# A third seven-product K pair in the feed-forward down projections, with its own sum tiles and a new unit order

A Trainium2 kernel in Tile, reviewed for correctness before it was run.

## The reference

~~~python
import math
import jax, jax.numpy as jnp
from jax import lax
import numpy as np
D_MODEL = 2048
BATCH = 1
SEQ = 256
DEPTH = 2
HEAD_DIM = 128
SGU_GROUPS = 8
SGU_CHUNK = 128
SGU_WIDTH = SGU_GROUPS * HEAD_DIM
NSA_HEADS = 8
NSA_KV_GROUPS = 2
NSA_REP = NSA_HEADS // NSA_KV_GROUPS
NSA_WIDTH = NSA_HEADS * HEAD_DIM
KV_WIDTH = NSA_KV_GROUPS * HEAD_DIM
CMP_LEN = 32
CMP_STRIDE = 16
SLC_LEN = 64
SLC_TOP_N = 16
WINDOW = 512
Q_BLOCK = 128
N_BRANCH = 3
FORCE_SCORE = 1e9
EVEN_IN_WIDTH = 2 * SGU_WIDTH + NSA_WIDTH + 6 * KV_WIDTH + N_BRANCH * NSA_HEADS
EVEN_MIX_WIDTH = SGU_WIDTH + NSA_WIDTH
CONV_WIDTH = D_MODEL
CONV_K = 3
D_FF = -(-8 * D_MODEL // (3 * 256)) * 256
N_EVEN = (DEPTH + 1) // 2
N_ODD = DEPTH // 2
EPS = 1e-6
NEG = -1e30
kernel_name = 'hybrid_sgu_nsa_shortconv_trunk'
def rmsnorm(x, g):
    xf = x.astype(jnp.float32)
    y = xf * lax.rsqrt(jnp.mean(xf * xf, axis=-1, keepdims=True) + EPS)
    return (y * g.astype(jnp.float32)).astype(x.dtype)
def masked_softmax(s, mask):
    s = jnp.where(mask, s.astype(jnp.float32), NEG)
    m = jnp.max(s, axis=-1, keepdims=True)
    p = jnp.exp(s - m) * mask
    return p / jnp.maximum(jnp.sum(p, axis=-1, keepdims=True), 1e-30)
def alibi_slopes(n):
    return 2.0 ** (-8.0 * jnp.arange(1, n + 1, dtype=jnp.float32) / n)
def swiglu(h, w_gate, w_up, w_down):
    return (jax.nn.silu(h @ w_gate) * (h @ w_up)) @ w_down
def compress_blocks(kv, pe, w1, w2):
    b, s, g, d = kv.shape
    r = CMP_LEN // CMP_STRIDE
    n_cmp = s // CMP_STRIDE - (r - 1)
    chunks = kv.reshape(b, s // CMP_STRIDE, CMP_STRIDE, g, d)
    blocks = jnp.concatenate([chunks[:, j:j + n_cmp] for j in range(r)], axis=2)
    blocks = blocks + pe[None, None, :, None, :]
    hid = jax.nn.gelu(jnp.einsum('bnlgd,lde->bnge', blocks, w1))
    return jnp.einsum('bnge,ef->bngf', hid, w2)
def selection_importance(p_cmp, n_slc):
    r1 = SLC_LEN // CMP_STRIDE
    r2 = CMP_LEN // CMP_STRIDE
    n_cmp = p_cmp.shape[-1]
    pad = [(0, 0)] * (p_cmp.ndim - 1) + [(r2 - 1, r1 * n_slc - n_cmp)]
    pp = jnp.pad(p_cmp, pad)
    terms = []
    for m in range(r1):
        for n in range(r2):
            st = m - n + r2 - 1
            terms.append(pp[..., st: st + r1 * (n_slc - 1) + 1: r1])
    return jnp.sum(jnp.stack(terms, axis=0), axis=0)
def nsa_attention(q, k_cmp, v_cmp, k_slc, v_slc, k_win, v_win, gates):
    b, s, g, r, d = q.shape
    n_cmp = k_cmp.shape[1]
    n_slc = s // SLC_LEN
    top_n = min(SLC_TOP_N, n_slc)
    scale = d ** -0.5
    slopes = alibi_slopes(g * r).reshape(g, r)
    cmp_idx = jnp.arange(n_cmp)
    cmp_end = cmp_idx * CMP_STRIDE + CMP_LEN - 1
    cmp_mid = (cmp_idx * CMP_STRIDE).astype(jnp.float32) + (CMP_LEN - 1) / 2
    ks_blocks = k_slc.reshape(b, n_slc, SLC_LEN, g, d).transpose(0, 3, 1, 2, 4)
    vs_blocks = v_slc.reshape(b, n_slc, SLC_LEN, g, d).transpose(0, 3, 1, 2, 4)
    kw_pad = jnp.pad(k_win, ((0, 0), (WINDOW, 0), (0, 0), (0, 0)))
    vw_pad = jnp.pad(v_win, ((0, 0), (WINDOW, 0), (0, 0), (0, 0)))
    b_ix = jnp.arange(b)[:, None, None, None]
    g_ix = jnp.arange(g)[None, :, None, None]
    blk_ids = jnp.arange(n_slc)
    def one_block(qb):
        q0 = qb * Q_BLOCK
        t = q0 + jnp.arange(Q_BLOCK)
        tf = t.astype(jnp.float32)
        qblk = lax.dynamic_slice_in_dim(q, q0, Q_BLOCK, axis=1)
        gblk = lax.dynamic_slice_in_dim(gates, q0, Q_BLOCK, axis=1)
        s_c = jnp.einsum('bqgrd,bngd->bgrqn', qblk, k_cmp).astype(jnp.float32) * scale
        s_c = s_c - slopes[None, :, :, None, None] * (tf[:, None] - cmp_mid[None, :])
        p_c = masked_softmax(s_c, cmp_end[None, :] <= t[:, None])
        o_c = jnp.einsum('bgrqn,bngd->bqgrd', p_c.astype(v_cmp.dtype), v_cmp)
        imp = selection_importance(jnp.sum(p_c, axis=2), n_slc)
        cur = t // SLC_LEN
        causal = blk_ids[None, :] <= cur[:, None]
        forced = (blk_ids[None, :] == 0) | (blk_ids[None, :] == cur[:, None]) | (blk_ids[None, :] == cur[:, None] - 1)
        score = jnp.where(forced, FORCE_SCORE, jnp.where(causal, imp, -1.0))
        _, idx = lax.top_k(score, top_n)
        kg = ks_blocks[b_ix, g_ix, idx]
        vg = vs_blocks[b_ix, g_ix, idx]
        key_pos = idx[..., None] * SLC_LEN + jnp.arange(SLC_LEN)
        mask_s = key_pos <= t[None, None, :, None, None]
        dist = tf[None, None, :, None, None] - key_pos.astype(jnp.float32)
        s_s = jnp.einsum('bqgrd,bgqnld->bgrqnl', qblk, kg).astype(jnp.float32) * scale
        s_s = s_s - slopes[None, :, :, None, None, None] * dist[:, :, None]
        p_s = masked_softmax(s_s.reshape(b, g, r, Q_BLOCK, -1), mask_s.reshape(b, g, 1, Q_BLOCK, -1))
        o_s = jnp.einsum('bgrqnl,bgqnld->bqgrd', p_s.reshape(s_s.shape).astype(vg.dtype), vg)
        kw = lax.dynamic_slice_in_dim(kw_pad, q0, Q_BLOCK + WINDOW, axis=1)
        vw = lax.dynamic_slice_in_dim(vw_pad, q0, Q_BLOCK + WINDOW, axis=1)
        s_pos = q0 - WINDOW + jnp.arange(Q_BLOCK + WINDOW)
        rel = t[:, None] - s_pos[None, :]
        mask_w = (rel >= 0) & (rel < WINDOW) & (s_pos[None, :] >= 0)
        s_w = jnp.einsum('bqgrd,bkgd->bgrqk', qblk, kw).astype(jnp.float32) * scale
        s_w = s_w - slopes[None, :, :, None, None] * rel.astype(jnp.float32)
        p_w = masked_softmax(s_w, mask_w)
        o_w = jnp.einsum('bgrqk,bkgd->bqgrd', p_w.astype(vw.dtype), vw)
        return gblk[..., 0:1] * o_c + gblk[..., 1:2] * o_s + gblk[..., 2:3] * o_w
    out = lax.map(one_block, jnp.arange(s // Q_BLOCK))
    return out.transpose(1, 0, 2, 3, 4, 5).reshape(b, s, g * r * d)
def sgu_nsa_mixer(h, w_in, w_out, sgu_w, sgu_b, sgu_g,
                  cmp_pe_k, cmp_w1_k, cmp_w2_k, cmp_pe_v, cmp_w1_v, cmp_w2_v):
    b, s, _ = h.shape
    proj = h @ w_in
    sizes = [SGU_WIDTH, SGU_WIDTH, NSA_WIDTH] + [KV_WIDTH] * 6 + [N_BRANCH * NSA_HEADS]
    splits = np.cumsum(sizes)[:-1].tolist()
    u, v, q, kc, vc, ks, vs, kw, vw, gt = jnp.split(proj, splits, axis=-1)
    u = jax.nn.gelu(u)
    v = rmsnorm(jax.nn.gelu(v).reshape(b, s, SGU_GROUPS, HEAD_DIM), sgu_g)
    w_causal = sgu_w * jnp.tril(jnp.ones((SGU_CHUNK, SGU_CHUNK), sgu_w.dtype))
    v_ch = v.reshape(b, s // SGU_CHUNK, SGU_CHUNK, SGU_GROUPS, HEAD_DIM)
    s_gate = jnp.einsum('gtp,bnpgc->bntgc', w_causal, v_ch) + sgu_b.T[None, None, :, :, None]
    y_a = u * s_gate.reshape(b, s, SGU_WIDTH)
    kv_shape = lambda z: z.reshape(b, s, NSA_KV_GROUPS, HEAD_DIM)
    k_cmp = compress_blocks(kv_shape(kc), cmp_pe_k, cmp_w1_k, cmp_w2_k)
    v_cmp = compress_blocks(kv_shape(vc), cmp_pe_v, cmp_w1_v, cmp_w2_v)
    gates = jax.nn.sigmoid(gt.reshape(b, s, NSA_KV_GROUPS, NSA_REP, N_BRANCH))
    y_b = nsa_attention(q.reshape(b, s, NSA_KV_GROUPS, NSA_REP, HEAD_DIM), k_cmp, v_cmp,
                        kv_shape(ks), kv_shape(vs), kv_shape(kw), kv_shape(vw), gates)
    return jnp.concatenate([y_a, y_b], axis=-1) @ w_out
def short_conv_mixer(h, w_in, conv_w, w_out):
    bg, cg, z = jnp.split(h @ w_in, 3, axis=-1)
    z = cg * z
    zc = lax.conv_general_dilated(z, conv_w[:, None, :], window_strides=(1,),
                                  padding=[(CONV_K - 1, 0)],
                                  dimension_numbers=('NWC', 'WIO', 'NWC'),
                                  feature_group_count=CONV_WIDTH)
    return (bg * zc) @ w_out
def setup_inputs(seed: int = 0) -> dict:
    key = jax.random.key(seed)
    ks = jax.random.split(key, 24)
    nrm = lambda k, shape, fan_in: jax.random.normal(k, shape, jnp.float32) * fan_in ** -0.5
    gain = lambda k, shape: 1.0 + 0.1 * jax.random.normal(k, shape, jnp.float32)
    return {
        'x': jax.random.normal(ks[0], (BATCH, SEQ, D_MODEL), jnp.float32),
        'norm_mix': gain(ks[1], (DEPTH, D_MODEL)),
        'norm_ffn': gain(ks[2], (DEPTH, D_MODEL)),
        'norm_f': gain(ks[3], (D_MODEL,)),
        'w_in_ab': nrm(ks[4], (N_EVEN, D_MODEL, EVEN_IN_WIDTH), D_MODEL),
        'w_out_ab': nrm(ks[5], (N_EVEN, EVEN_MIX_WIDTH, D_MODEL), EVEN_MIX_WIDTH),
        'sgu_w': nrm(ks[6], (N_EVEN, SGU_GROUPS, SGU_CHUNK, SGU_CHUNK), SGU_CHUNK),
        'sgu_b': gain(ks[7], (N_EVEN, SGU_GROUPS, SGU_CHUNK)),
        'sgu_g': gain(ks[8], (N_EVEN, SGU_GROUPS, HEAD_DIM)),
        'cmp_pe_k': 0.1 * jax.random.normal(ks[9], (N_EVEN, CMP_LEN, HEAD_DIM), jnp.float32),
        'cmp_w1_k': nrm(ks[10], (N_EVEN, CMP_LEN, HEAD_DIM, HEAD_DIM), CMP_LEN * HEAD_DIM),
        'cmp_w2_k': nrm(ks[11], (N_EVEN, HEAD_DIM, HEAD_DIM), HEAD_DIM),
        'cmp_pe_v': 0.1 * jax.random.normal(ks[12], (N_EVEN, CMP_LEN, HEAD_DIM), jnp.float32),
        'cmp_w1_v': nrm(ks[13], (N_EVEN, CMP_LEN, HEAD_DIM, HEAD_DIM), CMP_LEN * HEAD_DIM),
        'cmp_w2_v': nrm(ks[14], (N_EVEN, HEAD_DIM, HEAD_DIM), HEAD_DIM),
        'w_in_c': nrm(ks[15], (N_ODD, D_MODEL, 3 * CONV_WIDTH), D_MODEL),
        'conv_w': nrm(ks[16], (N_ODD, CONV_K, CONV_WIDTH), CONV_K),
        'w_out_c': nrm(ks[17], (N_ODD, CONV_WIDTH, D_MODEL), CONV_WIDTH),
        'w_gate': nrm(ks[18], (DEPTH, D_MODEL, D_FF), D_MODEL),
        'w_up': nrm(ks[19], (DEPTH, D_MODEL, D_FF), D_MODEL),
        'w_down': nrm(ks[20], (DEPTH, D_FF, D_MODEL), D_FF),
    }
def reference(x, norm_mix, norm_ffn, norm_f, w_in_ab, w_out_ab, sgu_w, sgu_b, sgu_g,
              cmp_pe_k, cmp_w1_k, cmp_w2_k, cmp_pe_v, cmp_w1_v, cmp_w2_v,
              w_in_c, conv_w, w_out_c, w_gate, w_up, w_down):
    h = x
    for i in range(DEPTH):
        j = i // 2
        hn = rmsnorm(h, norm_mix[i])
        if i % 2 == 0:
            mix = sgu_nsa_mixer(hn, w_in_ab[j], w_out_ab[j], sgu_w[j], sgu_b[j], sgu_g[j],
                                cmp_pe_k[j], cmp_w1_k[j], cmp_w2_k[j],
                                cmp_pe_v[j], cmp_w1_v[j], cmp_w2_v[j])
        else:
            mix = short_conv_mixer(hn, w_in_c[j], conv_w[j], w_out_c[j])
        h = h + mix
        h = h + swiglu(rmsnorm(h, norm_ffn[i]), w_gate[i], w_up[i], w_down[i])
    return rmsnorm(h, norm_f)
_drawn_inputs = setup_inputs
def setup_inputs(seed=0):
    import zlib
    import numpy as np
    out = dict(_drawn_inputs(seed))
    spreads = {}
    factors = {'cmp_pe_k': 8.0}
    for name, (base, spread) in spreads.items():
        noise = np.random.default_rng([zlib.crc32(name.encode()), seed]).standard_normal(out[name].shape)
        drawn = base * np.exp(spread * noise) if base else spread * noise
        out[name] = __import__('jax').numpy.asarray(drawn.astype(out[name].dtype))
    for name, factor in factors.items():
        out[name] = (out[name] * factor).astype(out[name].dtype)
    return out
~~~

## The kernel before

This version passed the check below.

Parts that the change does not touch are left out, as marked.

~~~python
from contextlib import ExitStack
import concourse.bass as bass
import concourse.tile as tile
from concourse import mybir
from concourse.masks import make_identity
from concourse._compat import with_exitstack
F32 = mybir.dt.float32
BF16 = mybir.dt.bfloat16
F32R = mybir.dt.float32r
AF = mybir.ActivationFunctionType
ALU = mybir.AluOpType
AX = mybir.AxisListType
P = 128
S = 256
MT = 2
D = 2048
KT = D // P
DFF = 5632
FKT = DFF // P
NW = 512
EPS = 1e-6
HEADS = 8
GELU_A = 0.7978845608028654
GELU_B = 0.044715
NEG = -1e30
RAWS = 6
MORE = 2
TS = 2
LATE_PAD = 32
AHEAD = 3
PROBS, VALUES = 4, 6
PARTS = (4, 4, 3)
SUMS = {4: 0, 6: 1}
BANK = ((1, 3), (2, 7))
P1, P5, P6, P7 = FREE = (0, 4, 5, 6)
class Operand:
    def __init__(self, h=None, l=None, sh=None, sl=None):
        self.h, self.l, self.sh, self.sl = h, l, sh, sl
    def tile(self, kt, m):
        sl = slice(m * P, (m + 1) * P)
        return self.h[:, kt, sl], self.l[:, kt, sl]
    def sum(self, kp, i):
        return self.sh[:, SUMS[kp], i], self.sl[:, SUMS[kp], i]
class Stream:
    def __init__(self, nc, raws, parts, psum):
        self.nc, self.raws, self.psum = nc, raws, psum
        self.ring, self.slot = [(parts, i) for i in range(AHEAD + 1)], 0
        self.sums = None
        self.raw_plan, self.units = [], []
        self.raw, self.hl, self.home = {}, {}, {}
        self.loaded = self.split_to = 0
        self.free = [raws] * RAWS
        self.soon = {}
        self.hooks = {}
        self.at_unit = 0
        self.turn = 0
    def plan(self, ap):
        self.raw_plan.append(ap)
        return len(self.raw_plan) - 1
    def bank(self, key):
        return self.psum[key in FREE].tile([P, NW], F32, name="pm" if key in FREE else "pg")
    def widen(self, pool):
        self.ring.insert(self.slot, (pool, len(self.ring)))
        self.sums = pool
        self.free += [pool] * MORE
    def gemm(self, w, groups, n0, src, done, tail=0, between=None):
        chunk = {"ps": None, "done": done}
        for gi, g in enumerate(groups):
            k0, gk = g if isinstance(g, tuple) else (g, 4)
            for k in range(k0, k0 + gk, 2):
                ri = self.plan(w[k * P:(k + 2) * P, n0:n0 + NW].rearrange("(k p) n -> p k n", p=P))
                self.units.append({"raw": ri, "k0": k, "src": src, "chunk": chunk, "frees": 1, "first": gi == 0 and k == k0,
                                   "last": gi == len(groups) - 1 and k == k0 + gk - 2, "tail": 0})
            if between and gi < len(groups) - 1:
# ... lines 75 to 78 left out
    def block(self, ws, form, src, begun, summed, done):
# ... lines 80 to 83 left out
        for kp, seven in order:
            k0 = 2 * kp
            wk = [w[(kb + k0) * P:(kb + k0 + 2) * P, n0:n0 + NW].rearrange("(k p) n -> p k n", p=P) for w, kb, n0 in ws]
            def t(k, m, k0=k0):
                return lambda: src.tile(k0 + k, m)
            def s(i, kp=kp):
                return lambda: src.sum(kp, i)
            if not seven:
                for n in range(2):
                    queue["n"].append((wk[n], {"frees": 1, "mms": [(k, t(k, m), BANK[n][m]) for m in range(MT)
                                                                    for k in range(2)]}))
            else:
                queue["s"].append((wk, t, s))
                queue["s"].extend([None] * 3)
        for c in pattern.replace(" ", ""):
            item = queue[c].pop(0)
# ... lines 100 to 102 left out
            elif item:
                wk, t, s = item
                ts = []
                ra, rb = self.plan(wk[0]), self.plan((wk, ts))
                sums13 = None
                def sum2(ra=ra, rb=rb, ts=ts):
                    self.nc.vector.tensor_add(self.raw[rb][:, 0], ts[0][:, 0], self.raw[rb][:, 1])
# ... lines 110 to 117 left out
                u = sevens.pop(0)
            else:
                u = sevens.pop(0)
                if len(sevens) == 1:
# ... lines 122 to 125 left out
            self.units.append(u)
        assert not queue["n"] and not queue["s"]
        self.on(last_sum, lambda: summed(0, chunk["banks"]))
        self.on(last_sum + 1, lambda: summed(1, chunk["banks"]))
        end = len(self.units)
        self.soon[end - 1] = lambda: done(0, chunk["banks"])
        self.soon[end] = lambda: done(1, chunk["banks"])
        for u, fn in begun:
            self.on(first + u, fn)
    def on(self, unit, fn, *args):
# ... lines 136 to 138 left out
    def load(self):
        while self.free and self.loaded < len(self.raw_plan):
            ap = self.raw_plan[self.loaded]
            pool = self.free.pop(0)
            t = pool.tile([P, 2 * NW], F32, name="raw", bufs=RAWS if pool is self.raws else MORE)
            v = t.rearrange("p (k n) -> p k n", n=NW)
            if isinstance(ap, tuple):
                (wa, wb), ts = ap
                ts.append(self.sums.tile([P, 3, NW], F32, name="ts", bufs=TS))
# ... lines 148 to 151 left out
                self.nc.sync.dma_start(out=v[:, 1], in_=wb[:, 1])
            else:
                self.nc.sync.dma_start(out=t.rearrange("p (k n) -> p k n", n=ap.shape[-1]), in_=ap)
            self.raw[self.loaded] = v
            self.home[self.loaded] = pool
            self.loaded += 1
    def split(self, pieces=None):
# ... lines 159 to 163 left out
        w = u.get("w", 2)
        src = u["ts"][0][:, u["at"]:u["at"] + w] if "ts" in u else self.raw[u["raw"]]
        pool, k = self.ring[self.slot]
        self.slot = (self.slot + 1) % len(self.ring)
        hv = pool.tile([P, 2, NW], F32R, name=f"wh{k}")
        lv = pool.tile([P, 2, NW], F32R, name=f"wl{k}")
        for ks in pieces or (slice(0, w),):
            nc.scalar.activation(hv[:, ks], src[:, ks], AF.Copy)
            if "then" in u:
                u["then"]()
# ... lines 174 to 181 left out
    def multiply(self, i, ms=range(MT)):
# ... lines 183 to 186 left out
        if "mms" in u:
            for x, (j, op, key) in enumerate(u["mms"]):
# ... lines 189 to 191 left out
                ps = c["banks"][key]
                xh, xl = op()
                nc.tensor.matmul(ps, xh, hv[:, j, :], start=uses[0] == (i, x), stop=False)
                nc.tensor.matmul(ps, xh, lv[:, j, :], start=False, stop=False)
                nc.tensor.matmul(ps, xl, hv[:, j, :], start=False, stop=uses[-1] == (i, x))
            return
        ps = c["ps"]
        for k in range(2):
            kt = u["k0"] + k
            for m in ms:
                xh, xl = u["src"].tile(kt, m)
                nc.tensor.matmul(ps[m], xh, hv[:, k, :], start=u["first"] and k == 0, stop=False)
                nc.tensor.matmul(ps[m], xh, lv[:, k, :], start=False, stop=False)
                nc.tensor.matmul(ps[m], xl, hv[:, k, :], start=False, stop=u["last"] and k == 1)
    def ahead(self, i):
        while self.split_to < min(len(self.units), i + 1 + min(len(self.ring) - 1, 2 + i // 8)):
# ... lines 208 to 211 left out
    def run(self):
        n = len(self.units)
        i = 0
        while i < n:
            self.at_unit = i
            u = self.units[i]
            c = u.get("chunk")
            if c is None:
                u["use"](*self.hl[i])
                self.ahead(i)
# ... lines 222 to 250 left out
def trunk(ctx: ExitStack, tc: tile.TileContext, x, norm_mix, norm_ffn, norm_f, w_in_ab, w_out_ab, sgu_w, sgu_b,
          sgu_g, cmp_pe_k, cmp_w1_k, cmp_w2_k, cmp_pe_v, cmp_w1_v, cmp_w2_v, w_in_c, conv_w, w_out_c, w_gate,
          w_up, w_down, out):
    nc = tc.nc
    ctx.enter_context(tc.manual_schedule())
    const = ctx.enter_context(tc.tile_pool(name="const", bufs=1))
    raws = ctx.enter_context(tc.tile_pool(name="raws", bufs=3))
    parts = ctx.enter_context(tc.tile_pool(name="parts", bufs=1))
    acts = ctx.enter_context(tc.tile_pool(name="acts", bufs=1))
    yp = ctx.enter_context(tc.tile_pool(name="yp", bufs=1))
    small = ctx.enter_context(tc.tile_pool(name="small", bufs=2))
    psg = ctx.enter_context(tc.tile_pool(name="psg", bufs=4, space=bass.MemoryType.PSUM))
    psm = ctx.enter_context(tc.tile_pool(name="psm", bufs=4, space=bass.MemoryType.PSUM))
# ... lines 264 to 266 left out
    h = acts.tile([P, MT, D], F32, name="h")
    a_h = acts.tile([P, KT, S], F32R, name="a_h")
    a_l = acts.tile([P, KT, S], F32R, name="a_l")
    row0 = const.tile([16, P], F32, name="row0")
# ... lines 271 to 273 left out
    ident = const.tile([P, P], F32, name="ident")
    make_identity(nc, ident)
    mhalf = const.tile([P, 8], F32, name="mhalf")
    nc.gpsimd.memset(mhalf, -0.5)
    def fold(n):
        t = const.tile([2 * n, n], F32, name=f"fold{n}")
# ... lines 280 to 285 left out
    gains = const.tile([P, 120], F32, name="gains")
    peT = const.tile([P, 64], F32, name="peT")
# ... lines 288 to 291 left out
    def rest_loads():
        t = tok.tile([P, MT, NW], F32, name="tk")
# ... lines 294 to 315 left out
    def transposed(src, c0):
        return [transposed_bank(src, c0 + 2 * b * P) for b in range(2)]
    def split_T(banks, dst, kt0, gain):
        dh, dl = dst
        for b, t in enumerate(banks):
            k0 = kt0 + 2 * b
            if gain is None:
                nc.scalar.activation(dh[:, k0:k0 + 2, :], t, AF.Copy)
                nc.vector.tensor_sub(dl[:, k0:k0 + 2, :], t, dh[:, k0:k0 + 2, :].bitcast(F32))
            else:
                gs = [gain[:, k0 + k:k0 + k + 1] for k in range(2)]
                for k, g in enumerate(gs):
                    nc.scalar.activation(dh[:, k0 + k, :], t[:, k, :], AF.Copy, scale=g)
                for k, g in enumerate(gs):
                    nc.vector.scalar_tensor_tensor(dl[:, k0 + k, :], t[:, k, :], g, dh[:, k0 + k, :].bitcast(F32),
                                                   op0=ALU.mult, op1=ALU.subtract)
    def square_sum(src, into):
        j = small.tile([P, NW], BF16, name="junk", bufs=1)
        nc.scalar.activation(j, src, AF.Square, accum_out=into)
    def rsqrt_mean(ss, n, width, name, r=None):
        v = small.tile([P, width], F32, name="v_" + name)
        nc.vector.tensor_scalar(v, ss, 1.0 / n, EPS, op0=ALU.mult, op1=ALU.add)
        if r is None:
            r = const.tile([P, width], F32, name="r_" + name)
        nc.gpsimd.tensor_tensor(r, v, mhalf[:, :width], op=ALU.pow)
        return r
    def row_scale(ssp, name, r=None):
        ss = small.tile([P, MT], F32, name="ss")
        nc.vector.tensor_reduce(ss, ssp, axis=AX.X, op=ALU.add)
        return rsqrt_mean(ss, D, MT, name, r)
    R = {}
    late = {}
    def x_split(src, dst, kp, gain=None):
        ks = slice(2 * kp, 2 * kp + 2)
        if kp not in SUMS:
            split_T([src.rearrange("p (k m) c -> p k (m c)", k=2)], (dst.h, dst.l), 2 * kp, gain)
            return
        xs = late["pool"].tile([P, 8, P], F32, name="xs")
        a = xs[:, :4]
        if gain is not None:
            for k in range(2):
                nc.scalar.activation(a[:, 2 * k:2 * k + 2], src[:, 2 * k:2 * k + 2], AF.Copy,
                                     scale=gain[:, 2 * kp + k:2 * kp + k + 1])
        elif src.space == bass.MemoryType.PSUM:
            nc.scalar.activation(a, src, AF.Copy)
        else:
            a = src
        v = a.rearrange("p (k m) c -> p k (m c)", k=2)
        nc.vector.tensor_sub(xs[:, 4:6], a[:, 0:2], a[:, 1:4:2])
        nc.vector.tensor_sub(xs[:, 6], a[:, 0], xs[:, 5])
        nc.vector.tensor_sub(xs[:, 7], a[:, 2], xs[:, 6])
        def parts():
            i = SUMS[kp]
            nc.scalar.activation(dst.h[:, ks], v, AF.Copy)
            nc.scalar.activation(dst.sh[:, i], xs[:, 4:], AF.Copy)
            nc.vector.tensor_sub(dst.l[:, ks], v, dst.h[:, ks].bitcast(F32))
            nc.vector.tensor_sub(dst.sl[:, i], xs[:, 4:], dst.sh[:, i].bitcast(F32))
        st.at(1, parts)
    def x_pair(src, c, dst, kp, gain=None):
        t = transposed_bank(src, c).rearrange("p k (m c) -> p (k m) c", m=MT)
        st.at(1, lambda: x_split(t, dst, kp, gain))
    def open_late():
        next_region()
        pool = late["pool"] = region("late")
        pool.tile([P, LATE_PAD], F32, name="pad")
        for n in ("a", "x"):
            for x in "hl":
                late[n + x] = pool.tile([P, len(SUMS), 4, P], F32R, name=f"s{n}_{x}")
        src_a.sh, src_a.sl = late["ah"], late["al"]
        st.widen(pool)
    def second_operand():
        src_x.h, src_x.l = (yp.tile([P, KT, S], F32R, name=f"y{i}") for i in range(2))
        if late:
            src_x.sh, src_x.sl = late["xh"], late["xl"]
    def summed(part, b):
        if part == 0:
            g, u = (late["pool"].tile([P, MT, NW], F32, name=n) for n in ("ga", "ub"))
            late["g"], late["u"] = g, u
            nc.scalar.activation(g[:, 0], b[P1], AF.Copy)
            return
        g, u = late["g"], late["u"]
        nc.vector.tensor_sub(u[:, 0], b[P6], g[:, 0])
        nc.vector.tensor_sub(g[:, 1], b[P7], u[:, 0])
        nc.vector.tensor_sub(u[:, 1], b[P5], g[:, 1])
        nc.vector.tensor_add(u[:, 0], b[P5], u[:, 0])
    R = {}
    def norm_from(name, gain):
        ssp = const.tile([P, MT, 4], F32, name="ssp_" + name)
        def squares(c, m):
            square_sum(h[:, m, c * NW:(c + 1) * NW], ssp[:, m, c:c + 1])
        def pair(kp):
            x_pair(h, kp * S, src_a, kp, gain)
        def scale():
            R[name] = row_scale(ssp, name)
        return squares, pair, scale
    def add_to_h(n2, squares=None):
        c0 = 2 * n2 * NW
        def sums(part, b):
            summed(part, b)
            if part:
                for n, t in enumerate((late["g"], late["u"])):
                    hs = h[:, :, c0 + n * NW:c0 + (n + 1) * NW]
                    nc.vector.tensor_add(hs, hs, t)
        def done(n, b):
            for m in range(MT):
                hs = h[:, m, c0 + n * NW:c0 + (n + 1) * NW]
                nc.vector.tensor_add(hs, b[BANK[n][m]], hs)
            if squares:
                st.at(1, lambda: [squares(2 * n2 + n, m) for m in range(MT)])
        return sums, done
    stage = ExitStack()
    def region(name, bufs=1):
        return stage.enter_context(tc.tile_pool(name=name, bufs=bufs, reuse_waits="tile"))
    def next_region():
        stage.close()
    mix = region("mix")
    tok = region("tok", 2)
    att = region("att", 2)
    xv = region("xv", 2)
    ssx = const.tile([P, MT, 4], F32, name="ssp_x")
    r0, r0q, r0h = (const.tile([P, MT], F32, name=n) for n in ("r_x", "r0q", "r0h"))
# ... lines 437 to 444 left out
    NC = 15
    dist, cbias, cmask = [], [], []
    def masks():
        for qt in range(MT):
            n = (qt + 1) * P
            d = mix.tile([P, n], F32, name=f"dist{qt}")
# ... lines 451 to 454 left out
            d = mix.tile([P, NC], F32, name=f"cd{qt}")
            nc.gpsimd.iota(d, pattern=[[32, NC]], base=31 - 2 * P * qt, channel_multiplier=-2,
                           allow_small_or_imprecise_dtypes=True)
            b = mix.tile([P, HEADS, NC], F32, name=f"cb{qt}")
# ... lines 459 to 462 left out
            k = mix.tile([P, HEADS, NC], F32, name=f"cm{qt}")
# ... lines 464 to 468 left out
    sw = mix.tile([P, 8, P], F32, name="sw")
    sg_b = mix.tile([P, 8 * P], F32, name="sg_b")
    w2 = mix.tile([P, 2, P], F32, name="w2")
    def mix_loads():
# ... lines 473 to 476 left out
        nc.gpsimd.affine_select(out=sw, in_=sw, compare_op=ALU.is_ge, fill=0.0, base=0, pattern=[[0, 8], [-1, P]],
                                channel_multiplier=1)
    src_a, src_x = Operand(a_h, a_l), Operand()
    G4 = [0, 4, 8, 12]
    win = w_in_ab[0]
    kv = {}
    def to_tok(ps, scale, width=NW):
        t = tok.tile([P, MT, NW], F32, name="tk")
        for m in range(MT):
            nc.scalar.activation(t[:, m, :width], ps[m][:, :width], AF.Copy, scale=scale[:, m:m + 1])
        return t
    xc, hid = {}, {}
    def done_cmp(ps):
        x_scale()
        t = []
        def later(i):
            w = tok.tile([P, MT * NW], F32, name="tk")[:, :64 * NC].rearrange("p (l g c) -> p l g c", l=32, g=2)
            v = transposed_bank(t[0], i * S).rearrange("p g (c l) -> p l g c", l=16)
            for j in range(2):
                pe = peT[:, i * 32 + 16 * j:i * 32 + 16 * j + 16]
                nc.vector.tensor_add(w[:, 16 * j:16 * j + 16], v[:, :, :, j:j + NC],
                                     pe[:, :, None, None].to_broadcast([P, 16, 2, NC]))
            xc[i] = yp.tile([P, 32, 2, 2 * NC], F32R, name=f"y{i}")
            w = w.rearrange("p l g c -> p l (g c)")
            nc.scalar.activation(xc[i][:, :, 0], w, AF.Copy)
            nc.vector.tensor_sub(xc[i][:, :, 1], w, xc[i][:, :, 0].bitcast(F32))
        st.at(1, lambda: t.append(to_tok(ps, r0)))
        st.at(2, lambda: later(0))
        st.at(3, lambda: later(1))
    def cmp_hidden(i, q):
        w1 = (cmp_w1_k, cmp_w1_v)[i][0, 8 * q:8 * q + 8].rearrange("l d e -> d l e")
        def use(wh, wl):
# ... lines 509 to 515 left out
            if q == 3:
                v = att.tile([P, 2 * S], F32, name="s")[:4 * NC, :P]
# ... lines 518 to 520 left out
    def cmp_gelu(i, hv):
        t = bank()[:, :2 * NC]
        nc.tensor.matmul(t, hv, fold60, start=True, stop=True)
        v = small.tile([P, 2 * NC], F32, name="hw")
        nc.vector.tensor_copy(v, t)
        q = small.tile([P, 2 * NC], F32, name="hq")
# ... lines 527 to 533 left out
    def cmp_act(i, q, v):
        nc.vector.tensor_scalar(q, q, 0.5, 0.5, op0=ALU.mult, op1=ALU.add)
        if i == 0:
            hid[i] = mix.tile([P, 2 * NC], F32, name="hgk")
            nc.vector.tensor_mul(hid[i], q, v)
        else:
            q, v = (t.rearrange("p (g c) -> p g c", g=2)[:, :, None, :].to_broadcast([P, 2, 4, NC]) for t in (q, v))
            nc.vector.tensor_mul(hgv[:, :, :, :NC], q, v)
        st.at(1, cmp_out_k if i == 0 else cmp_out_v)
    def cmp_out_k():
        t = bank()
        nc.tensor.matmul(t[:, :2 * NC], w2[:, 0], hid[0], start=True, stop=True)
        kc = mix.tile([P, 2, NC], F32, name="kc")
        nc.vector.tensor_copy(kc, t[:, :2 * NC].rearrange("p (g c) -> p g c", g=2))
        kv["kc"] = kc
    hgv = mix.tile([P, 2, 4, 32], F32, name="hgv")
    csp = [mix.tile([P, 4, 32], F32, name=f"cs{i}") for i in range(2)]
    pcT = mix.tile([P, 4, P], F32, name="pcT")
    for t in (hgv, *csp, pcT):
        nc.gpsimd.memset(t, 0.0)
    def cmp_out_v():
# ... lines 555 to 558 left out
        vc = mix.tile([P, 2, P], F32, name="vc")
        nc.vector.tensor_copy(vc, t[:, :2 * P].rearrange("p (g c) -> p g c", g=2))
        kv["vc"] = vc
    kT = mix.tile([P, 2, 2, S], F32, name="kT")
    def done_kv(br):
        def done(ps):
            t = tok.tile([P, MT, NW], F32, name="tk")
            kv[br] = mix.tile([P, MT, S], F32, name=f"kv{br}")
            for m in range(MT):
                nc.scalar.activation(t[:, m, :S], ps[m][:, :S], AF.Copy, scale=r0[:, m:m + 1])
                nc.scalar.activation(kv[br][:, m], ps[m][:, S:], AF.Copy, scale=r0[:, m:m + 1])
            def later():
                b = bank()
# ... lines 572 to 577 left out
    gate = mix.tile([P, MT, 24], F32, name="gate")
    wg = []
    def gate_load():
        wg.append(xv.tile([P, 4 * S], F32, name="xv")[:, :KT * 24].rearrange("p (k n) -> p k n", n=24))
        nc.gpsimd.dma_start(out=wg[0], in_=win[:, 4608:4632].rearrange("(k p) n -> p k n", p=P))
    def gate_split():
        t = xv.tile([P, 4 * S], F32R, name="xv")[:, :KT * 48].rearrange("p (k a n) -> p k a n", a=2, n=24)
        nc.scalar.activation(t[:, :, 0], wg[0], AF.Copy)
        nc.vector.tensor_sub(t[:, :, 1], wg[0], t[:, :, 0].bitcast(F32))
        wg.append(t)
    def gate_part(q):
        if q == 0:
            wg.append(bank())
        for kt in range(4 * q, 4 * q + 4):
            for xs in (a_h, a_l):
                nc.tensor.matmul(wg[2][:48, :S], wg[1][:, kt].rearrange("p a n -> p (a n)"), xs[:, kt],
                                 start=kt == 0 and xs is a_h, stop=kt == KT - 1 and xs is a_l)
        if q == 3:
            t = att.tile([P, 2 * S], F32, name="s")[:48, :S]
# ... lines 597 to 605 left out
    qT = mix.tile([P, HEADS, S], F32, name="qT")
# ... lines 607 to 616 left out
    def scores(hd, qt):
# ... lines 618 to 621 left out
        s = att.tile([P, 2, S], F32, name="s")
        for b in range(2):
            nc.vector.scalar_tensor_tensor(s[:, b, :n], dist[qt], 2.0 ** -(hd + 1), sv[:, b], op0=ALU.mult, op1=ALU.add)
        mx = small.tile([P, 2], F32, name="mx")
        nc.vector.tensor_reduce(mx, s[:, :, :n], axis=AX.X, op=ALU.max, negate=True)
        st.at(1, lambda: exponents(hd, qt, s, mx))
    def exponents(hd, qt, s, mx):
        n = (qt + 1) * P
        sm = small.tile([P, 2], F32, name="sm")
# ... lines 631 to 633 left out
    def weigh(hd, qt, s, sm):
        n = (qt + 1) * P
        cf = small.tile([P, 2], F32, name="cf")
# ... lines 637 to 641 left out
    def probs_T(hd, qt):
        g, nb = hd // 4, qt + 1
        if hd % 4 == 0:
            pT[g, qt] = att.tile([P, 2, nb, 4, P], F32, name=f"pT{qt}", bufs=1)
        s = prob.pop((hd, qt))
        t = bank()
        tv = t[:, :2 * nb * P].rearrange("p (b k q) -> p b k q", b=2, k=nb)
        for b in range(2):
            for k in range(nb):
                nc.tensor.transpose(tv[:, b, k], s[:, b, k * P:(k + 1) * P], ident)
        nc.scalar.activation(pT[g, qt][:, :, :, hd % 4, :], tv, AF.Copy)
    def compressed(g, qt):
        t = bank()
# ... lines 655 to 659 left out
        mx = small.tile([P, 4], F32, name="cmx")
        nc.vector.tensor_reduce(mx, s, axis=AX.X, op=ALU.max)
        nc.vector.tensor_sub(s, s, mx[:, :, None].to_broadcast([P, 4, NC]))
        st.at(1, lambda: exp_compressed(g, qt, s))
    def exp_compressed(g, qt, s):
        nc.scalar.activation(s, s, AF.Exp)
        st.at(1, lambda: weigh_compressed(g, qt, s))
    def weigh_compressed(g, qt, s):
        nc.vector.tensor_mul(s, s, cmask[qt][:, 4 * g:4 * g + 4])
        sm = small.tile([P, 4], F32, name="csm")
# ... lines 670 to 673 left out
        nc.vector.tensor_mul(sm, sm, gv[:, :, 0])
        nc.vector.tensor_mul(s, s, sm[:, :, None].to_broadcast([P, 4, NC]))
    def compressed_T(g, qt):
        t = bank()
# ... lines 678 to 681 left out
    def values(g, qt):
        o = bank()
        p, first = pT.pop((g, qt)), True
        if src_x.h is None:
            second_operand()
        y_h, y_l = src_x.h, src_x.l
        for b in range(2):
            for k in range(qt + 1):
# ... lines 690 to 694 left out
        hs, qs = slice(8 + 4 * g, 12 + 4 * g), slice(qt * P, (qt + 1) * P)
        nc.scalar.activation(y_h[:, hs, qs], ov, AF.Copy)
        nc.vector.tensor_sub(y_l[:, hs, qs], ov, y_h[:, hs, qs].bitcast(F32))
    def attention(first, step):
# ... lines 699 to 709 left out
    def spatial_weights():
        for b in range(2):
            t = bank()
            for g in range(4):
                nc.tensor.transpose(t[:, g * P:(g + 1) * P], sw[:, 4 * b + g], ident)
            nc.scalar.activation(wT[:, 4 * b:4 * b + 4], t.rearrange("p (g t) -> p g t", t=P), AF.Copy)
    ssv = const.tile([P, MT, 8], F32, name="ssv")
    rv = const.tile([P, MT, 8], F32, name="rv")
    def done_v(c):
        gs = slice(4 * c, 4 * c + 4)
        def done(ps):
            vg[c] = xv.tile([P, 4 * S], F32, name="xv").rearrange("p (m c) -> p m c", m=MT)
# ... lines 722 to 724 left out
        def squares():
            j = tok.tile([P, MT, NW], F32, name="tk")
            nc.scalar.activation(j, vg[c], AF.Square)
            st.at(1, lambda: norm(j))
        def norm(j):
            nc.vector.tensor_reduce(ssv[:, :, gs], j.rearrange("p m (g c) -> p m g c", c=P), axis=AX.X, op=ALU.add)
            v = small.tile([P, MT, 4], F32, name="v_v")
# ... lines 732 to 742 left out
    def done_u(c):
# ... lines 744 to 753 left out
        def done(ps):
            t = tok.tile([P, MT, NW], F32, name="tk")
# ... lines 756 to 759 left out
        def gated(t):
            for b in range(2):
                for k in range(2):
                    g = 4 * c + 2 * b + k
                    us = t[:, :, (2 * b + k) * P:(2 * b + k + 1) * P]
                    nc.vector.scalar_tensor_tensor(us, sp[b][:, k * S:(k + 1) * S].rearrange("p (m c) -> p m c", m=MT),
                                                   g_sgub[:, g:g + 1], us, op0=ALU.add, op1=ALU.mult)
            st.at(2, lambda: split_T(transposed(t, 0), (src_x.h, src_x.l), 4 * c, None))
        return done
    cmp_units = [cmp_hidden(i, q) for i in range(2) for q in range(4)]
    st.gemm(win, [(0, 2), (2, 2), (4, 2), (6, 2), 8, 12], 3072, src_a, done_cmp)
    st.gemm(win, G4, 3584, src_a, done_kv(0))
    st.gemm(win, G4, 4096, src_a, done_kv(1), between=cmp_units)
    st.gemm(win, G4, 2048, src_a, done_q(0), between=cmp_units)
    st.gemm(win, G4, 2560, src_a, done_q(1), between=cmp_units)
    st.gemm(win, G4, 1024, src_a, done_v(0))
    st.gemm(win, G4, 1536, src_a, done_v(1))
    st.gemm(win, G4, 0, src_a, done_u(0))
    st.gemm(win, G4, 512, src_a, done_u(1))
    on = st.on
    for u in range(6):
        on(u, x_tiles, u + 2)
    for u in range(8):
        on(min(u, 6), x_squares, u // 2, u % 2)
    on(3, rest_loads)
    on(9, mix_loads)
    on(6, masks)
    on(7, rest_T)
    on(10, gate_load)
    on(14, gate_split)
    for q in range(4):
        on(16 + q, gate_part, q)
    on(24, spatial_weights)
    attention(42, 2)
    N8 = [(k, k in SUMS) for k in range(8)], "nnnnn sns sns sns sns nnn"
    F8 = [(k, k in (4, 6)) for k in range(8)], "nnnnnn sns sns sns sns nn"
    N6 = [(k, k in SUMS) for k in range(6)], "nnn nn sn sn sn s nn"
    begun = []
    f0 = norm_from("f0", g_ffn[0])
    def out_ab(c, squares, pair, scale):
        def done(ps):
            if c == 0:
                open_late()
            for m in range(MT):
                hs = h[:, m, c * NW:(c + 1) * NW]
                nc.vector.tensor_add(hs, ps[m], hs)
                squares(c, m)
            st.at(1, lambda: pair(2 * c))
            st.at(1 if c < 3 else 2, lambda: pair(2 * c + 1))
            if c == 3:
                st.at(3, scale)
        return done
    for c in range(4):
        st.gemm(w_out_ab[0], [0, 8, 12, 4], c * NW, src_x, out_ab(c, *f0))
    def feed_forward(layer, rname, norm):
        c0 = 0
        for part, nb in enumerate(PARTS):
            for c in range(c0, c0 + nb):
                def done(n, b, c=c, kb=4 * c0):
                    g, u = late["g"], late["u"]
                    for m in range(MT):
                        t = (g, u)[n][:, m]
                        nc.vector.tensor_add(t, b[BANK[n][m]], t)
                    def later():
                        for m in range(MT):
                            r = R[rname][:, m:m + 1]
                            if n == 0:
                                nc.scalar.activation(g[:, m], g[:, m], AF.Silu, scale=r)
                            else:
                                nc.vector.scalar_tensor_tensor(g[:, m], u[:, m], r, g[:, m], op0=ALU.mult, op1=ALU.mult)
                    st.at(1, later)
                def pairs(b, c=c, c0=c0):
                    if c == c0 and b == 0:
                        second_operand()
                    x_pair(late["g"], b * S, src_x, 2 * (c - c0) + b)
                st.block([(w_gate[layer], 0, c * NW), (w_up[layer], 0, c * NW)], F8 if c == 0 else N8, src_a, begun[:],
                         summed, done)
                begun[:] = [(2, lambda p=pairs: p(0)), (3, lambda p=pairs: p(1))]
            last = part == len(PARTS) - 1
            for n2 in range(2):
                if last and layer == 1 and n2 == 1:
                    break
                sums, done = add_to_h(n2, norm[0] if last else None)
                ws = [(w_down[layer], 4 * c0, 2 * n2 * NW), (w_down[layer], 4 * c0, (2 * n2 + 1) * NW)]
                st.block(ws, N8 if nb == 4 else N6, src_x, begun[:], sums, done)
                begun[:] = norm[1](n2) if last else []
            c0 += nb
    def then_pairs(pair, scale):
        def begin(n2):
            k = 4 * n2
            if n2 == 0:
                return [(1, lambda: (pair(0), pair(1))), (2, lambda: (pair(2), pair(3)))]
            return [(1, lambda: pair(4)), (2, lambda: pair(5)), (3, lambda: pair(6)), (4, lambda: pair(7)), (5, scale)]
        return begin
    squares, pair, scale = norm_from("c1", g_mix[1])
    feed_forward(0, "f0", (squares, then_pairs(pair, scale)))
    cv = {}
    top = ExitStack()
    wc = w_in_c[0]
    def open_conv():
        cv["p"] = top.enter_context(tc.tile_pool(name="convt", bufs=2, reuse_waits="tile"))
        r2 = cv["r2"] = const.tile([P, MT], F32, name="r2")
        nc.vector.tensor_mul(r2, R["c1"], R["c1"])
    def done_cz(c):
        def done(n, b):
            if c == 0 and n == 0:
                open_conv()
            g, u = late["g"], late["u"]
            for m in range(MT):
                t = (g, u)[n][:, m]
                nc.vector.tensor_add(t, b[BANK[n][m]], t)
            def later():
                if n:
                    nc.vector.tensor_mul(g, u, g)
                else:
                    for m in range(MT):
                        nc.scalar.activation(g[:, m], g[:, m], AF.Copy, scale=cv["r2"][:, m:m + 1])
            st.at(1, later)
        def conv(b):
            if b == 0:
                cv[c] = cv["p"].tile([P, 4, S], F32, name="zc")
            v = transposed_bank(late["g"], b * S)
            def later():
                for k in range(2):
                    kt = 4 * c + 2 * b + k
                    o, z = cv[c][:, 2 * b + k], v[:, k]
                    nc.scalar.activation(o, z, AF.Copy, scale=g_conv[2][:, kt:kt + 1])
                    for j, lag in ((1, 1), (0, 2)):
                        nc.vector.scalar_tensor_tensor(o[:, lag:], z[:, :S - lag], g_conv[j][:, kt:kt + 1],
                                                       o[:, lag:], op0=ALU.mult, op1=ALU.add)
            st.at(1, later)
        return done, [(2, lambda: conv(0)), (3, lambda: conv(1))]
    def done_bg(c):
        def done(n, b):
            t = (late["g"], late["u"])[n]
            for m in range(MT):
                nc.vector.tensor_add(t[:, m], b[BANK[n][m]], t[:, m])
            def later():
                for m in range(MT):
                    nc.scalar.activation(t[:, m], t[:, m], AF.Copy, scale=R["c1"][:, m:m + 1])
            st.at(1, later)
        def gated(n, b):
            if c == 0 and n == 0 and b == 0:
                second_operand()
            y = cv[c + n][:, 2 * b:2 * b + 2]
            t = transposed_bank((late["g"], late["u"])[n], b * S)
            def later():
                nc.vector.tensor_mul(y, t, y)
                st.at(1, lambda: x_split(y.rearrange("p k (m c) -> p (k m) c", m=MT), src_x, 2 * (c + n) + b))
            st.at(1, later)
        if c == 0:
# ... lines 911 to 915 left out
    for c in (0, 2):
        for cc in (c, c + 1):
            done, then = done_cz(cc)
            st.block([(wc, 0, D + cc * NW), (wc, 0, 2 * D + cc * NW)], order, src_a, begun[:], summed, done)
            begun[:] = then
            order = N8
        done, then = done_bg(c)
        st.block([(wc, 0, c * NW), (wc, 0, (c + 1) * NW)], N8, src_a, begun[:], summed, done)
        begun[:] = then
    squares, pair, scale = norm_from("f1", g_ffn[1])
    begin = then_pairs(pair, scale)
    for n2 in range(2):
        sums, done = add_to_h(n2, squares)
        st.block([(w_out_c[0], 0, 2 * n2 * NW), (w_out_c[0], 0, (2 * n2 + 1) * NW)], N8 if n2 else F8, src_x, begun[:], sums,
                 done)
        begun[:] = begin(n2)
    nf = {}
    ssf = const.tile([P, MT, 4], F32, name="ssp_o")
    ov = out[0].rearrange("(m p) d -> p m d", p=P)
    def load_gain(c):
        nf[c] = nf["p"].tile([P, NW], F32, name="nfg")
        nc.gpsimd.dma_start(out=nf[c], in_=norm_f[c * NW:(c + 1) * NW].partition_broadcast(P))
    def gain(c):
        hs = h[:, :, c * NW:(c + 1) * NW]
        nc.vector.tensor_mul(hs, hs, nf[c][:, None, :].to_broadcast([P, MT, NW]))
    def last_squares(c, m):
        square_sum(h[:, m, c * NW:(c + 1) * NW], ssf[:, m, c:c + 1])
    def last_begin(n2):
        def gains():
            top.close()
            nf["p"] = region("norm", 2)
            load_gain(0)
            load_gain(1)
        return [(1, gains), (3, lambda: gain(0)), (4, lambda: gain(1)), (5, lambda: (load_gain(2), load_gain(3)))]
    def last(c):
# ... lines 951 to 962 left out
        def done_tail(m, ps):
            add(m, ps)
            v = small.tile([P, 1], F32, name="nf_v")
            nc.vector.scalar_tensor_tensor(v, ssf[:, m, 3:4], 1.0 / D, nf_ss[:, m:m + 1], op0=ALU.mult, op1=ALU.add)
            r = small.tile([P, 1], F32, name="nf_r")
# ... lines 968 to 970 left out
            for q, dma in zip((0, 3, 1, 2), (nc.sync, nc.scalar, nc.sync, nc.scalar)):
                hs = hm[:, q * NW:(q + 1) * NW]
                if q == 0:
                    nc.scalar.activation(hs, hs, AF.Copy, scale=r)
                else:
                    nc.vector.tensor_scalar_mul(hs, hs, r)
                dma.dma_start(out=ov[:, m, q * NW:(q + 1) * NW], in_=hs)
        return done_tail if c == 3 else done
    nf_ss = const.tile([P, MT], F32, name="nf_ss")
    feed_forward(1, "f1", (last_squares, last_begin))
    u0 = len(st.units)
    for c in (2, 3):
        w = w_down[1][4 * sum(PARTS[:2]) * P:]
        st.gemm(w, [0, 4, 8], c * NW, src_x, last(c), tail=AHEAD + 1 if c == 3 else 0)
    for u, fn in begun:
        on(u0 + u, fn)
    nc.sync.dma_start(out=row0, in_=norm_mix[0].rearrange("(k p) -> k p", p=P))
    x_load(nc.sync, 0)
    one = small.tile([P, 1], F32, name="one")
    nc.scalar.activation(one, mhalf[:, :1], AF.Copy)
    g_ps = bank()
    def keep_warm(n):
# ... lines 993 to 1011 left out
    st.run()
    stage.close()
_INS = ['x', 'norm_mix', 'norm_ffn', 'norm_f', 'w_in_ab', 'w_out_ab', 'sgu_w', 'sgu_b', 'sgu_g', 'cmp_pe_k', 'cmp_w1_k',
        'cmp_w2_k', 'cmp_pe_v', 'cmp_w1_v', 'cmp_w2_v', 'w_in_c', 'conv_w', 'w_out_c', 'w_gate', 'w_up', 'w_down']
_OUTS = [((1, 256, 2048), 'float32')]
def kernel(**inputs):
# ... lines 1018 to 1024 left out
    for name in _INS:
        a = _np.ascontiguousarray(inputs[name])
        arrays[f"in_{name}_dram"] = a
        args.append(nc.dram_tensor(f"in_{name}_dram", a.shape, _mybir.dt.from_np(a.dtype), kind="ExternalInput").ap())
    for i, (shape, dtype) in enumerate(_OUTS):
        dt = _mybir.dt.from_np(_np.dtype(dtype))
        args.append(nc.dram_tensor(f"out_{i}_dram", shape, dt, kind="ExternalOutput").ap())
# ... lines 1032 to 1037 left out
~~~

## The change

The down projections of the four-chunk feed-forward parts now use the seven-product (Strassen–Winograd) form for K pairs 4, 5 and 6 instead of only 4 and 6, which saves TensorE work. `Operand` keeps a dict of sum tiles per pair, so an operand can carry an extra pair. The extra pair's two tiles live in a small pool, opened in the space that the convolution pool uses between the two feed-forwards. A new unit order `D8` interleaves the added units.

~~~diff
--- before.py
+++ after.py
@@ -30,18 +30,20 @@
 AHEAD = 3
 PROBS, VALUES = 4, 6
 PARTS = (4, 4, 3)
 SUMS = {4: 0, 6: 1}
+THIRD = 5
 BANK = ((1, 3), (2, 7))
 P1, P5, P6, P7 = FREE = (0, 4, 5, 6)
 class Operand:
-    def __init__(self, h=None, l=None, sh=None, sl=None):
-        self.h, self.l, self.sh, self.sl = h, l, sh, sl
+    def __init__(self, h=None, l=None):
+        self.h, self.l, self.sums = h, l, {}
     def tile(self, kt, m):
         sl = slice(m * P, (m + 1) * P)
         return self.h[:, kt, sl], self.l[:, kt, sl]
     def sum(self, kp, i):
-        return self.sh[:, SUMS[kp], i], self.sl[:, SUMS[kp], i]
+        h, l = self.sums[kp]
+        return h[:, i], l[:, i]
 class Stream:
     def __init__(self, nc, raws, parts, psum):
         self.nc, self.raws, self.psum = nc, raws, psum
         self.ring, self.slot = [(parts, i) for i in range(AHEAD + 1)], 0
@@ -346,9 +348,9 @@
     R = {}
     late = {}
     def x_split(src, dst, kp, gain=None):
         ks = slice(2 * kp, 2 * kp + 2)
-        if kp not in SUMS:
+        if kp not in dst.sums:
             split_T([src.rearrange("p (k m) c -> p k (m c)", k=2)], (dst.h, dst.l), 2 * kp, gain)
             return
         xs = late["pool"].tile([P, 8, P], F32, name="xs")
         a = xs[:, :4]
@@ -364,13 +366,13 @@
         nc.vector.tensor_sub(xs[:, 4:6], a[:, 0:2], a[:, 1:4:2])
         nc.vector.tensor_sub(xs[:, 6], a[:, 0], xs[:, 5])
         nc.vector.tensor_sub(xs[:, 7], a[:, 2], xs[:, 6])
         def parts():
-            i = SUMS[kp]
+            sh, sl = dst.sums[kp]
             nc.scalar.activation(dst.h[:, ks], v, AF.Copy)
-            nc.scalar.activation(dst.sh[:, i], xs[:, 4:], AF.Copy)
+            nc.scalar.activation(sh, xs[:, 4:], AF.Copy)
             nc.vector.tensor_sub(dst.l[:, ks], v, dst.h[:, ks].bitcast(F32))
-            nc.vector.tensor_sub(dst.sl[:, i], xs[:, 4:], dst.sh[:, i].bitcast(F32))
+            nc.vector.tensor_sub(sl, xs[:, 4:], sh.bitcast(F32))
         st.at(1, parts)
     def x_pair(src, c, dst, kp, gain=None):
         t = transposed_bank(src, c).rearrange("p k (m c) -> p (k m) c", m=MT)
         st.at(1, lambda: x_split(t, dst, kp, gain))
@@ -380,14 +382,16 @@
         pool.tile([P, LATE_PAD], F32, name="pad")
         for n in ("a", "x"):
             for x in "hl":
                 late[n + x] = pool.tile([P, len(SUMS), 4, P], F32R, name=f"s{n}_{x}")
-        src_a.sh, src_a.sl = late["ah"], late["al"]
+        src_a.sums = {kp: (late["ah"][:, i], late["al"][:, i]) for kp, i in SUMS.items()}
         st.widen(pool)
-    def second_operand():
+    def second_operand(third=None):
         src_x.h, src_x.l = (yp.tile([P, KT, S], F32R, name=f"y{i}") for i in range(2))
         if late:
-            src_x.sh, src_x.sl = late["xh"], late["xl"]
+            src_x.sums = {kp: (late["xh"][:, i], late["xl"][:, i]) for kp, i in SUMS.items()}
+        if third:
+            src_x.sums[THIRD] = third
     def summed(part, b):
         if part == 0:
             g, u = (late["pool"].tile([P, MT, NW], F32, name=n) for n in ("ga", "ub"))
             late["g"], late["u"] = g, u
@@ -792,9 +796,10 @@
     on(24, spatial_weights)
     attention(42, 2)
     N8 = [(k, k in SUMS) for k in range(8)], "nnnnn sns sns sns sns nnn"
     F8 = [(k, k in (4, 6)) for k in range(8)], "nnnnnn sns sns sns sns nn"
-    N6 = [(k, k in SUMS) for k in range(6)], "nnn nn sn sn sn s nn"
+    D8 = [(k, k in SUMS or k == THIRD) for k in range(8)], "nn sns sns sns sns sns sns nn"
+    D6 = [(k, k in SUMS) for k in range(6)], "nnn nn sn sn sn s nn"
     begun = []
     f0 = norm_from("f0", g_ffn[0])
     def out_ab(c, squares, pair, scale):
         def done(ps):
@@ -810,8 +815,10 @@
                 st.at(3, scale)
         return done
     for c in range(4):
         st.gemm(w_out_ab[0], [0, 8, 12, 4], c * NW, src_x, out_ab(c, *f0))
+    top = ExitStack()
+    third = []
     def feed_forward(layer, rname, norm):
         c0 = 0
         for part, nb in enumerate(PARTS):
             for c in range(c0, c0 + nb):
@@ -829,9 +836,13 @@
                                 nc.vector.scalar_tensor_tensor(g[:, m], u[:, m], r, g[:, m], op0=ALU.mult, op1=ALU.mult)
                     st.at(1, later)
                 def pairs(b, c=c, c0=c0):
                     if c == c0 and b == 0:
-                        second_operand()
+                        if c == 0:
+                            top.close()
+                            pool = top.enter_context(tc.tile_pool(name="third", bufs=1, reuse_waits="tile"))
+                            third[:] = [pool.tile([P, 4, P], F32R, name=f"t{i}") for i in range(2)]
+                        second_operand(third)
                     x_pair(late["g"], b * S, src_x, 2 * (c - c0) + b)
                 st.block([(w_gate[layer], 0, c * NW), (w_up[layer], 0, c * NW)], F8 if c == 0 else N8, src_a, begun[:],
                          summed, done)
                 begun[:] = [(2, lambda p=pairs: p(0)), (3, lambda p=pairs: p(1))]
@@ -840,9 +851,9 @@
                 if last and layer == 1 and n2 == 1:
                     break
                 sums, done = add_to_h(n2, norm[0] if last else None)
                 ws = [(w_down[layer], 4 * c0, 2 * n2 * NW), (w_down[layer], 4 * c0, (2 * n2 + 1) * NW)]
-                st.block(ws, N8 if nb == 4 else N6, src_x, begun[:], sums, done)
+                st.block(ws, D8 if nb == 4 else D6, src_x, begun[:], sums, done)
                 begun[:] = norm[1](n2) if last else []
             c0 += nb
     def then_pairs(pair, scale):
         def begin(n2):
@@ -853,11 +864,11 @@
         return begin
     squares, pair, scale = norm_from("c1", g_mix[1])
     feed_forward(0, "f0", (squares, then_pairs(pair, scale)))
     cv = {}
-    top = ExitStack()
     wc = w_in_c[0]
     def open_conv():
+        top.close()
         cv["p"] = top.enter_context(tc.tile_pool(name="convt", bufs=2, reuse_waits="tile"))
         r2 = cv["r2"] = const.tile([P, MT], F32, name="r2")
         nc.vector.tensor_mul(r2, R["c1"], R["c1"])
     def done_cz(c):
~~~

## The check

The check is the build for the chip, then a run in the instruction-level simulator with its race detector on. The run must end, and the outputs must be finite and agree with the reference within bounds. The ways it can end:

A. it passes
B. a data race: two accesses to the same memory (SBUF, PSUM or DRAM) that nothing orders, a PSUM bank conflict among them
C. a semaphore race: a wait that different increments can meet, or an increment or clear that is not ordered with a wait and can change what the wait sees
D. deadlock or hang: instructions wait on each other for ever, whether the build finds the cycle, the simulator stops, or the run times out
E. NaN or inf turns up in an output or on the way
F. wrong values: finite, but they differ from the reference by more than the check allows
G. a read of memory that was never written or still holds another tile's data, or an access out of bounds
H. the build refuses the kernel: no space, an operand or instruction that the hardware rules do not allow, or a check of the builder such as low-precision accumulation
I. the chip stops the program with an error

## The review, before the run

**Unit counts.** `D8` has five plain pairs, so 10 `n`, and three sevens, so 12 `s`. Its pattern holds 2+6+2 = 10 `n` and 12 `s`, so the queue assert holds. `D6` is the old `N6`. The sevens fall at units 2,4,5,7 / 8,10,11,13 / 14,16,17,19. If `last_sum` is the third unit of the last seven (that line is not shown), it is 17. `summed` then runs at 17 and 18 and `done` at 21 and 22, the same spacing as `F8`. Safe.

**Third pool.** Two `[P, 4, P]` tiles take 4 KiB per partition. `convt` takes 8 KiB in the same place, so there is room. The first `top.close()` is empty. `open_conv` closes `third` after layer 0's last use. Layer 1 closes `convt` after `w_out_c`, and `gains` closes `third` before `norm` opens. Safe.

**Operand dict.** `second_operand()` without an argument, in `gated`, rebuilds `sums` without key 5, and `w_out_c` stays on pairs 4 and 6. In the three-chunk part, pair 5 still gets sums that nobody reads. This is wasteful but harmless for values. Shapes match: `h[:, i]` is `[P, P]` in both forms.

**PSUM.** `D8` reaches its first seven at unit 2, while the pair 6 and 7 transposes come at units 2 and 3. The live `pm` banks are P1 plus two transposes, then P1, P5, P7 and one transpose, then the four products at unit 5. That just fits four slots, provided slots come from a free list.

**`ts`, TS = 2.** Pairs 4, 5 and 6 now follow each other. The raw for pair 6's sums is number 11 and pair 4's is number 3, exactly the eight raw buffers apart. The third `ts` DMA may be written into the program before pair 4's last `ts` reads. That DMA sits on the sync queue and the reads on other engines, so this could be only a stall. It is still doubtful.

**`xs`, the least trusted place.** `xs = late["pool"].tile([P, 8, P], F32, name="xs")` comes from `region("late")` with one buffer. `x_split` fills it, and `parts` reads it one unit later through `st.at(1, parts)`. Before the change only pairs 4 and 6 used it, and they were never on neighbouring units. Now `if kp not in dst.sums` also sends pair 5 here, and pairs 4 and 5 are begun at units 2 and 3 of one block: `(2, lambda p=pairs: p(0)), (3, lambda p=pairs: p(1))`.

Trace that block, the gate/up block after chunk `c0 + 2`:
- Unit 2: `pairs(0)` transposes pair 4 and books `x_split(4)` for unit 3.
- Unit 3: `pairs(1)` was booked while planning, so it stands ahead of `x_split(4)` in the hook list. It books `x_split(5)` for unit 4. Then `x_split(4)` writes `xs` and books `parts(4)` for unit 4.
- Unit 4: the list is `x_split(5)`, then `parts(4)`.

So `x_split(5)` asks for the only `xs` slot while pair 4's tile still has readers to come. Its first write is `nc.scalar.activation(a, src, AF.Copy)` on ScalarE. The slot is released only after `parts(4)`, whose `nc.scalar.activation(sh, xs[:, 4:], AF.Copy)` comes later on the same in-order engine under `manual_schedule()`. The write waits for a release that stands behind it, which is a cycle. The Trainium skill's PSUM page describes the ScalarE queue as strict FIFO, so nothing can overtake.

The hook runner is not shown. A first-in-first-out list is the natural reading, and running the list in reverse also puts `x_split(5)` first at unit 4. Only a runner that gives later-booked hooks priority at some units would avoid this.

**Numerics.** One more Winograd pair on split float32r operands adds little error.

Chances: A 13%, B 2%, C 1%, D 72%, E 1%, F 3%, G 5%, H 3%, I 0%.

Forecast: D.

## The result

The version deadlocked.

~~~text
DeadlockException: Deadlock detected!
Tile xs_4442 (needed by I-4443, InstActivation from kernel.py::362) is waiting for a slot of tag 'xs' (without tag= or offset=, a tile's tag is its name) of pool 'late' (bufs=1); all of that tag's slots are held by xs_4416.
Tile raw_4462 (needed by I-4463, InstDMACopy from kernel.py::156) is waiting for a slot of tag 'raw' (without tag= or offset=, a tile's tag is its name) of pool 'raws' (bufs=6); all of that tag's slots are held by raw_4264, raw_4300, raw_4325, raw_4387, raw_4438, raw_4440.
Tile pm_4496 (needed by I-4497, InstMatmult from kernel.py::196) is waiting for a slot of tag 'pm' (without tag= or offset=, a tile's tag is its name) of pool 'psm' (bufs=4); all of that tag's slots are held by pm_4411, pm_4451, pm_4484, pm_4488.
If the tiles on a line above must be live at the same time, raise bufs= for their tag or give some of them another tag.
  line 1043, in kernel: with _tile.TileContext(nc) as tc:
~~~

## The repair

A later version passed the same check. Against the failing version:

~~~diff
--- before.py
+++ after.py
@@ -25,19 +25,19 @@
 NEG = -1e30
 RAWS = 6
 MORE = 2
 TS = 2
 LATE_PAD = 32
 AHEAD = 3
 PROBS, VALUES = 4, 6
 PARTS = (4, 4, 3)
 SUMS = {4: 0, 6: 1}
-THIRD = 5
+THIRD = 2
 BANK = ((1, 3), (2, 7))
 P1, P5, P6, P7 = FREE = (0, 4, 5, 6)
 class Operand:
     def __init__(self, h=None, l=None):
         self.h, self.l, self.sums = h, l, {}
     def tile(self, kt, m):
         sl = slice(m * P, (m + 1) * P)
         return self.h[:, kt, sl], self.l[:, kt, sl]
     def sum(self, kp, i):
~~~

## Why

The fault is two `xs` tiles that must be live at once under a tag with one slot. `xs = late["pool"].tile([P, 8, P], F32, name="xs")` takes its slot from pool `late`, which `region("late")` opens with `bufs=1`. `x_split` fills the tile, and `parts` reads it one unit later through `st.at(1, parts)`.

Before the change, `if kp not in SUMS` sent only pairs 4 and 6 this way. With `THIRD = 5` and `if kp not in dst.sums`, pair 5 goes too. Pairs 4 and 5 come from the same chunk and are begun on neighbouring units: `(2, lambda p=pairs: p(0)), (3, lambda p=pairs: p(1))`.

Line 362 of the failing file, counted from the diff hunk, is `nc.scalar.activation(a, src, AF.Copy)`. This is the path with no gain and a PSUM source, which in the code shown only `pairs` in `feed_forward` takes. The events in code order are:

1. Unit 2: pair 4 is transposed.
2. Unit 3: pair 5 is transposed, then `x_split` of pair 4 writes its `xs`. This is the holder, `xs_4416`.
3. Unit 4: `x_split` of pair 5 asks for `xs`. This is the waiter, `xs_4442`, first written by I-4443 on ScalarE.
4. Unit 4, after that: `parts` of pair 4 reads the holder, beginning with ScalarE copies.

The waiter's first write needs the holder released. The release needs the ScalarE copy of `xs[:, 4:]` in `parts`, which stands behind I-4443 on the same in-order engine, and `manual_schedule()` is in force. That is the cycle.

The hook runner is left out, but the numbers fit this order. Between `pm_4411` and `xs_4416` lie four numbers, room for the four transposes of one bank. `pm_4411` is still held, as pair 5's bank would be, since I-4443 is its only reader. After I-4443 come three subtractions and the four instructions of `parts`, which reach 4450, just before `pm_4451`.

The `raw` and `pm` lines of the message look like consequences. The raw buffers are read by splits that begin on ScalarE, and one `pm` slot is stuck behind I-4443. That is inferred, since parts of `split` and `run` are left out.

The repair is one line, `THIRD = 2`. The seven-product pairs become 2, 4 and 6, the first pair of chunks `c0 + 1`, `c0 + 2` and `c0 + 3`. Their partners 3, 5 and 7 take `split_T` and need no `xs`. Each block that begins the pairs of one of these chunks therefore makes one `xs`, filled at unit 3 and read by `parts` at unit 4, with no second request in that block. Pair 2 is also split before any down block needs it.

This cures the cause. `D8` keeps its pattern and counts, five plain pairs and three sevens; only which pairs they are changes. The dict in `Operand`, the `third` pool, `top` and `D6` are unchanged by the repair and passed with it, so none of them had to change.

Raising `bufs` for `xs` to 2 (4 KiB more per partition), or running `parts` of pair 4 before `x_split` of pair 5, would also break the cycle on paper. Neither was run, and whether `late` has the room is not shown. The message does not name the feed-forward part. By code order the first collision is in part 0 of layer 0.

## On a chip

The build stopped, so there is no program to load. The Trainium skill's PSUM page gives ScalarE a strict FIFO queue, so a program with these waits would hang. With the wait left out, pair 5's copy would overwrite `xs[:, :4]` of pair 4 before `parts` read it, which by the code would give wrong operands.

## The review in hindsight

The review forecast D and named the tile. The deciding step was following the two bookings of one block, unit by unit, to "the list is `x_split(5)`, then `parts(4)`", and then noticing that the first of these writes and the second reads on the same in-order engine. The message confirms it: the waiter is the ScalarE copy the review quoted, and the holder is the earlier `xs`.

The hook runner was not visible, and the review said so. It also checked that reversed list order gives the same result at unit 4, which holds. Its PSUM and `ts` doubts are closed for the repaired version, which passed with the same `D8` pattern. No real flaw in the trace.

## What to carry to other kernels

When a change lets more cases through a branch that allocates a tile, recount how many tiles of that tag are live together, using the units at which each one is filled and last read or written. With one slot, check that the next first write comes after every read and write of the previous tile that the same engine does, in that engine's program order, and that the reads and writes on other engines do not depend on work behind that write. If such a read or write stands behind the write on an in-order engine whose order `manual_schedule()` fixes, the wait can never be met. Choosing cases whose lifetimes do not meet can cure this without more memory.
